# A change to a kernel

A Trainium2 kernel in raw Bass. Each change is traced through the code before it is run; then its result is given, and at the end why.

## The inputs

From the reference program:

~~~python
D_MODEL = 2048
BATCH = 1
SEQ = 512
DEPTH = 1
CTX_LEN = 256
GRID_W = 64
N_DIR = 2
D_MIX = D_MODEL
SSD_WIDTH = D_MIX // 2
GDN_WIDTH = D_MIX - SSD_WIDTH
SSD_HEAD_DIM = 64
SSD_HEADS = SSD_WIDTH // SSD_HEAD_DIM
SSD_GROUPS = 2
SSD_HEADS_PER_GROUP = SSD_HEADS // SSD_GROUPS
SSD_STATE = 128
SSD_CONV_DIM = SSD_WIDTH + 2 * SSD_GROUPS * SSD_STATE
GDN_HEAD_DIM = 128
GDN_HEADS = GDN_WIDTH // GDN_HEAD_DIM
GDN_CONV_DIM = 3 * GDN_WIDTH
CONV_K = 5
CHUNK = 128
EPS = 1e-6
OFF_XBC = D_MIX
OFF_DT = OFF_XBC + SSD_CONV_DIM
OFF_QKV = OFF_DT + N_DIR * SSD_HEADS
OFF_BETA = OFF_QKV + GDN_CONV_DIM
OFF_ALPHA = OFF_BETA + N_DIR * GDN_HEADS
IN_DIM = OFF_ALPHA + N_DIR * GDN_HEADS
DEPTH_2 = 2
N_MEM = 256
W_MEM = D_MODEL // 4
W_CONV = (D_MODEL - W_MEM) // 2
W_DIFF = D_MODEL - W_MEM - W_CONV
W_MIX = W_CONV + W_DIFF + W_MEM
CONV_GROUP_DIM = 128
CONV_GROUPS = W_CONV // CONV_GROUP_DIM
CONV_WIDTH = 3
DIFF_V_DIM = 128
DIFF_HALF_DIM = 64
MEM_HEAD_DIM = 128
def setup_inputs(seed=0):
    out = dict(first_inputs(seed))
    for name, value in second_inputs(seed + 1).items():
        if name != "x":
            out[name + "_2"] = value
    return out
def setup_inputs(seed=0):
    import zlib
    import numpy as np
    out = dict(_drawn_inputs(seed))
    spreads = {}
    factors = {'c_ctx': 3.634,
     'b_ada': 3.205,
     'conv_ssd_b': 5.177,
     'ssd_d': 3.224,
     'ssd_norm_w': 2.763,
     'gdn_norm_w': 4.775,
     'conv_b_2': 6.095,
     'diff_q_norm_g_2': 7.679,
     'diff_k_norm_g_2': 8.0,
     'lambda_k2_2': 5.373,
     'diff_head_norm_g_2': 7.5,
     'mem_norm_g_2': 8.0,
     'mem_q_norm_g_2': 8.0,
     'mem_k_norm_g_2': 8.0}
    for name, (base, spread) in spreads.items():
        noise = np.random.default_rng([zlib.crc32(name.encode()), seed]).standard_normal(out[name].shape)
        drawn = base * np.exp(spread * noise) if base else spread * noise
        out[name] = jnp.asarray(drawn.astype(out[name].dtype))
    for name, factor in factors.items():
        out[name] = (out[name] * factor).astype(out[name].dtype)
    return out
~~~

## The kernel

This version passes the check below. Parts that the changes do not touch are left out, as marked.

~~~python
import numpy as np
import concourse.bass as bass
from concourse import mybir
from contextlib import ExitStack
F32 = mybir.dt.float32
F32R = mybir.dt.float32r
BF16 = mybir.dt.bfloat16
ACT = mybir.ActivationFunctionType
ALU = mybir.AluOpType
AX = mybir.AxisListType
P = 128
D = 2048
KT = D // P
LAT, CTX = 512, 256
TOK = LAT + CTX
EPS = 1e-6
# ... lines 17 to 20 left out
XBC = SSD_W + 2 * SSD_G * SSD_N
OFF_XBC = D
# ... lines 23 to 31 left out
LAYERS = 2
W_CONV, W_DIFF, W_MEM = 768, 768, 512
IN2 = 4 * W_CONV + 4 * W_DIFF + 2 * W_MEM
MEMTOK = 256
DH, MH = W_DIFF // P, W_MEM // P
# ... lines 37 to 43 left out
def constants():
# ... lines 45 to 56 left out
    for d in range(2):
        for v in range(NLEVEL - 1):
# ... lines 59 to 63 left out
            for r in (slice(0, HALF), slice(HALF, P)):
# ... lines 65 to 70 left out
ROWS = [
    [("b_ada", 48), ("pre_norm_w", 16), ("post_norm_w", 16)],
# ... lines 73 to 77 left out
COL = {}
for _t, _rows in enumerate(ROWS):
    _at = 0
    for _name, _n in _rows:
        COL[_name] = _t * P + _at
        _at += _n
NMOD = 2 * KT
COL["mod"] = len(ROWS) * P
NCOL = COL["mod"] + 2 * NMOD
# ... lines 87 to 97 left out
    def sb(self, name, shape, dt=F32):
        return self.ctx.enter_context(self.nc.sbuf_tensor(f"{self.name}_{name}", shape, dt))
    def pb(self, name, n=512):
        return self.ctx.enter_context(self.nc.psum_tensor(f"{self.name}_{name}", [P, n], F32))
    def sem(self, name):
        self.sems.append(self.nc.alloc_semaphore(f"{self.name}_{name}"))
        return self.sems[-1]
def bc(ap, n, at):
    v = ap.unsqueeze(at)
    shape = list(v.shape)
    shape[at] = n
    return v.to_broadcast(shape)
def front_inputs(inp):
    def blocks(w, n):
        a = np.ascontiguousarray(w).reshape(KT // 2, 2, P, n, 512)
        return a.transpose(3, 0, 2, 1, 4).reshape(n, KT // 2, P, 1024)
    params = np.zeros((P, len(ROWS) * P), np.float32)
    for rows in ROWS:
        for name, n in rows:
            v = inp[name].reshape(-1)
            if name in ("diff_q_norm_g_2", "diff_k_norm_g_2"):
                v = np.concatenate([inp[name], inp[name]], axis=1).reshape(-1)
            params[:, COL[name]:COL[name] + n] = v.reshape(n, P).T
    cT = np.concatenate([inp["c"].reshape(KT, P), inp["c_ctx"].reshape(KT, P)]).T
    return {
        "w_ada": blocks(inp["w_ada"][0], 3 * D // 512),
        "w_kv": np.concatenate([blocks(w, 2 * W_MEM // 512) for w in inp["w_mem_kv_2"]]),
        "xT": np.concatenate([inp["x"][0], inp["ctx"][0]]).T,
        "memT": inp["mem_2"][0].T,
        "params": params,
# ... lines 128 to 173 stand in the diff
        row_ready, mod_turned = ph.sem("row_ready"), ph.sem("mod_turned")
        kv_taken = ph.sem("kv_taken")
# ... lines 176 to 181 stand in the diff
                def store_kv(r):
                    for j in range(2):
                        sp.wait_ge(kv_taken, 2 * r + j + 1)
                        row = r % 2 * 512 + j * 256
                        sp.dma_start(dr.mkvT[r // 2][row:row + 256, :].rearrange("(m p) t -> p m t", p=P),
# ... lines 187 to 204 stand in the diff
                    if i - DEEP in kv_at and kv_at[i - DEEP] < NK - 1:
# ... lines 206 to 238 stand in the diff
                                pe.wait_ge(m_lo, 4)
                            else:
                                pe.wait_ge(kv_taken, 2 * b)
                        pe.wait_ge(lo_d, split_no[i] + 1)
                        for k in range(UK):
                            kt = 2 * u + k
                            for m in range(4):
                                for n, (w, ut) in enumerate(((whi, u_hi), (whi, u_lo), (wlo, u_hi))):
# ... lines 247 to 258 stand in the diff
                        mm.then_inc(m_summed, 1)
                    if i == XVAR_AT - 1:
                        pe.wait_ge(x_added, KT)
                        pe.matmul(pst[0][:], ones[:], xsq[:, (KT - 1) % XBUF, 0:LAT], start=True, stop=True)
                        pe.matmul(pst[1][:, 0:CTX], ones[:], xsq[:, (KT - 1) % XBUF, LAT:TOK], start=True, stop=True).then_inc(x_summed, 1)
                for b in range(NB):
                    if b not in rows_at.values():
                        turn_rows(b)
            @block.scalar
            def _(act):
# ... lines 269 to 305 stand in the diff
                        if k >= XBUF:
                            act.wait_ge(x_added, k - XBUF + 2)
                        act.activation(xsq[:, k % XBUF, :], x_sb[:, k, :], ACT.Square).then_inc(x_squared, 1)
                    if i == XVAR_AT + 2:
                        act.wait_ge(var_ready, 1)
# ... lines 311 to 361 stand in the diff
                        if k:
                            dve.tensor_tensor(xsq[:, k % XBUF, :], xsq[:, k % XBUF, :], xsq[:, (k - 1) % XBUF, :], ALU.add)
                        dve.drain().then_inc(x_added, 1)
                    if i == XVAR_AT:
                        dve.wait_ge(x_summed, 1)
# ... lines 367 to 373 stand in the diff
                    if i in scale_at:
                        k = scale_at[i]
                        dve.tensor_tensor(x_sb[:, k, :], x_sb[:, k, :], rs[:], ALU.mult)
                    if i in take_at:
                        take(take_at[i])
                    if i in kv_at:
                        take_kv(kv_at[i])
# ... lines 381 to 399 stand in the diff
W_UK = 4
W_U = KT // W_UK
W_DEEP, W_LEAD = 5, 3
W_TILES = [("s", 0), ("B", 0), ("C", 0)] + [("x", n) for n in range(4)] + [("k", n) for n in range(8)] + [("B", 1), ("C", 1)] \
    + [("z", n) for n in range(4)] + [("x", n) for n in range(4, 8)] + [("v", n) for n in range(8)] + [("q", n) for n in range(2)] \
    + [("z", n) for n in range(4, 8)] + [("q", n) for n in range(2, 8)] + [("z", n) for n in range(8, 16)]
def in_units(w_in):
    w = np.ascontiguousarray(w_in[0])
    start = {"B": OFF_XBC + SSD_W, "C": OFF_XBC + SSD_W + SSD_G * SSD_N, "x": OFF_XBC,
             "q": OFF_QKV, "k": OFF_QKV + GDN_W, "v": OFF_QKV + 2 * GDN_W, "z": 0}
    out = np.zeros((len(W_TILES), W_U, P, W_UK * P), np.float32)
    for t, (kind, n) in enumerate(W_TILES):
        if kind == "s":
            cut = np.zeros((D, P), np.float32)
            cut[:, 0:BETA0] = w[:, OFF_DT:OFF_DT + BETA0]
            cut[:, BETA0:NSMALL] = w[:, OFF_BETA:OFF_BETA + NSMALL - BETA0]
# ... lines 416 to 423 left out
def project_and_scan(nc, dr, cols, c_lat, x, stage, w_loaded, wg, kv_stored, tq, ident):
    UK, DEEP, SLOTS, OB = W_UK, W_DEEP, 4, 3
# ... lines 426 to 428 left out
    LEAD = W_LEAD
    seq = unit_order()
    NU = len(seq)
    last = [seq.index((t, W_U - 1)) for t in range(len(W_TILES))]
# ... lines 433 to 468 left out
    def adds_before(i):
        return sum(1 for j, s in step_at.items() if s in off_no and j + 4 < i)
# ... lines 471 to 475 left out
    for q in range(D // 512):
        for kt in range(KT):
            gate_at[free.pop(0)] = (q, kt)
        gate_stored_at[max(gate_at) + 1 + DEEP] = q
        free = free[2:]
    gate_load_at = {i + DEEP - 1: q * KT + kt for i, (q, kt) in gate_at.items()}
    with Phase(nc, "proj") as ph:
        u_hi, u_lo = ph.sb("u_hi", [P, KT, TOK], F32R), ph.sb("u_lo", [P, KT, TOK], F32R)
        whi, wlo = ph.sb("whi", [P, SLOTS, UK, P], F32R), ph.sb("wlo", [P, SLOTS, UK, P], F32R)
# ... lines 485 to 511 left out
        def banks(t):
            if t == LEAD - 1:
                return s1, s2
            n = (t + 1) % 2 if t < LEAD else t % 2
            return lat[n], ctx[n]
        def user_before(t):
            return t - LEAD if t < LEAD + 2 else t - 2
        hi_ready, lo_ready, unit_done = ph.sem("hi_ready"), ph.sem("lo_ready"), ph.sem("unit_done")
# ... lines 520 to 524 left out
        turned, taken, cb_done, cb_taken = ph.sem("turned"), ph.sem("taken"), ph.sem("cb_done"), ph.sem("cb_taken")
# ... lines 526 to 532 left out
        def heads(ap):
            return bc(ap, SSD_P, 2)
# ... lines 535 to 547 left out
        def conv_cols(t, tap):
            kind, n = W_TILES[t]
            if kind in ("x", "B", "C"):
                ch = {"x": 0, "B": 8, "C": 10}[kind] + n
                w0, b0 = COL["conv_ssd_w"] + tap * (XBC // P) + ch, COL["conv_ssd_b"] + ch
                return cols[:, w0:w0 + 1], cols[:, b0:b0 + 1]
            w0 = COL["conv_gdn_w"] + tap * (3 * GDN_W // P) + {"q": 0, "k": 8, "v": 16}[kind] + n
            return cols[:, w0:w0 + 1], None
        def wait_target(eng, t):
            kind, n = W_TILES[t]
            if kind in ("B", "C"):
                if n:
                    eng.wait_ge(off_done, LCH * 2)
                    eng.wait_ge(turned, turn_no["b", 0, 1] + 1)
                    eng.wait_ge(cb_done, 1)
            elif kind == "z" and n < 8:
# ... lines 564 to 566 left out
            elif ob_no[t] >= OB:
# ... lines 568 to 570 left out
                else:
                    eng.wait_ge(turned, turn_no["x", W_TILES[o][1], 1] + 1)
        u_at = {3: range(2, 9), 4: range(9, 11), 5: range(11, 13), 6: range(13, 15), 7: range(15, 17), 8: range(17, 18)}
        with nc.Block() as block:
            @block.sync
            def _(sp):
# ... lines 577 to 587 left out
                def load_gate(j):
                    if j == 0:
                        for n in range(2):
                            sp.wait_ge(kv_stored[n], 16 * LAYERS * 2 * W_MEM // 512)
                    if j >= 2:
                        sp.wait_ge(g_used, j - 1)
                    q, kt = divmod(j, KT)
                    sp.dma_start(wg[:, j % 2, :], dr.w_ada[2 * D // 512 + q, kt // 2, :, kt % 2 * 512:(kt % 2 + 1) * 512]).then_inc(g_loaded[j % 2], 16)
                for i in range(NU + TAIL):
                    if DEEP <= i < NU:
                        sp.wait_ge(lo_ready, i - DEEP + 1)
                        sp.dma_start(stage[:, i % DEEP, :, :].rearrange("p k n -> p (k n)"), dr.in_units[seq[i][0], seq[i][1]])\
                            .then_inc(w_loaded[i % DEEP], 16)
# ... lines 601 to 641 left out
                sp.wait_ge(g_stored, 16 * D // 512)
            @block.gpsimd
            def _(pool):
# ... lines 645 to 653 left out
                def mask(n):
                    pool.wait_ge(e_loaded[n % 2], 32 * (n // 2 + 1))
                    for d in range(2):
                        op = pool.tensor_tensor(E[:, n % 2, d], E[:, n % 2, d], bc(neg[:, d, :], LCH, 1), ALU.add)
                    op.then_inc(e_masked, 1)
                def add_off(i):
# ... lines 660 to 663 left out
                    pool.tensor_tensor(y[:, c, :], y[:, c, :], tmp[:, n % 2, :], ALU.add).then_inc(y_added, 1)
                for g in range(SSD_G):
# ... lines 666 to 672 left out
                    if g:
                        pool.wait_ge(turned, turn_no["y", 4 * g - 1, 0] + 1)
# ... lines 675 to 685 left out
            def _(pe):
                def start_unit(i):
                    t, hu = seq[i]
                    if hu == 0 and t >= LEAD:
# ... lines 690 to 695 left out
                def products(i, k):
                    t, hu = seq[i]
                    kt = hu * UK + k
                    if t < LEAD:
                        pe.wait_ge(u_left, kt + 1)
                    for n, (w, ut) in enumerate(((whi, u_hi), (whi, u_lo), (wlo, u_hi))):
                        at = dict(start=(kt == n == 0), stop=(kt == KT - 1 and n == 2))
                        mm = pe.matmul(banks(t)[0][:], w[:, i % SLOTS, k, :], ut[:, kt, 0:LAT], **at)
                        if width(t) > LAT:
                            mm = pe.matmul(banks(t)[1][:, 0:CTX], w[:, i % SLOTS, k, :], ut[:, kt, LAT:TOK], **at)
                    return mm
                def turn(e):
# ... lines 708 to 718 left out
                    mm.then_inc(turned, 1)
# ... lines 720 to 753 left out
                def decay(i):
                    if i == 17:
                        pe.wait_ge(dec_d, 3)
                        pe.wait_ge(taps_done, conv_no[LEAD - 1] + 1)
# ... lines 758 to 786 left out
                for k in range(UK):
                    for n in range(LEAD):
                        mm = products(n, k)
                        if k == UK - 1:
                            mm.then_inc(unit_done, 1)
                for i in range(LEAD, NU):
# ... lines 793 to 795 left out
                    mm.then_inc(unit_done, 1)
                    between(i)
            @block.scalar
            def _(act):
                def split(i):
                    act.wait_ge(w_loaded[i % DEEP], 16 * (i // DEEP + 1))
                    if i >= SLOTS:
                        act.wait_ge(unit_done, i - SLOTS + 1)
                    act.activation(whi[:, i % SLOTS, :, :], stage[:, i % DEEP, :, :], ACT.Copy).then_inc(hi_ready, 1)
                def move_u(k):
                    m0 = COL["mod"]
# ... lines 807 to 810 left out
                def round_u(k):
                    act.wait_ge(moved, k + 1)
                    act.activation(u_hi[:, k, :], x[:, k, :], ACT.Copy).then_inc(u_rounded, 1)
                def evacuate(t):
                    kind, n = W_TILES[t]
                    act.wait_ge(unit_done, last[t] + 1)
# ... lines 817 to 836 left out
                def decay(i):
                    if i == 15:
# ... lines 839 to 843 left out
                        act.activation(ab, ab, ACT.Exp, scale=-1.0).then_inc(dec_a, 1)
                    if i == 17:
# ... lines 846 to 848 left out
                        act.activation(sg, lnu, ACT.Exp, scale=-1.0).then_inc(dec_a, 1)
# ... lines 850 to 876 left out
                for i in range(LEAD * W_U, NU + TAIL):
# ... lines 878 to 888 left out
                    if i in sum_at:
# ... lines 890 to 893 left out
                        act.activation(tmp[:, n % 2, :], zt[:, n % 4, :], ACT.Square).then_inc(squared, 1)
                    if i - 1 in norm_at:
                        act.wait_ge(var_ready, norm_at[i - 1] + 1)
                        act.activation(rsg, rsg, ACT.Sqrt).then_inc(root_ready, 1)
            @block.vector
            def _(dve):
                def split(i):
                    dve.wait_ge(hi_ready, i + 1)
                    dve.tensor_tensor(wlo[:, i % SLOTS, :, :], stage[:, i % DEEP, :, :], whi[:, i % SLOTS, :, :].bitcast(F32), ALU.subtract)\
                        .then_inc(lo_ready, 1)
                def left_u(k):
                    dve.wait_ge(u_rounded, k + 1)
                    dve.tensor_tensor(u_lo[:, k, :], x[:, k, :], u_hi[:, k, :].bitcast(F32), ALU.subtract).then_inc(u_left, 1)
# ... lines 907 to 921 left out
                def decay(i):
                    if i == 14:
                        dve.wait_ge(evacuated, 1)
                        dve.wait_ge(b_loaded, 64)
                        dve.tensor_scalar(xs, raw, bias[:, 0:1], None, ALU.add).then_inc(dec_d, 1)
# ... lines 927 to 974 left out
                def take(e):
                    kind, n, part = e
                    dve.wait_ge(turned, turn_no[e] + 1)
# ... lines 978 to 984 left out
                def step(s):
# ... lines 986 to 993 left out
                    if s in st_no:
# ... lines 995 to 998 left out
                        else:
                            dve.tensor_tensor(by_head(hs), by_head(hs), heads(tq[:, Q_ETOT, c, r0:r0 + HG]), ALU.mult)
                            dve.drain()
                            dve.tensor_tensor(hs, hs, s1[:], ALU.add).then_inc(h_ready, 1)
                def weights(n):
# ... lines 1004 to 1011 left out
                    dve.tensor_tensor(M[:, n % 2], E[:, n % 2, 0], E[:, n % 2, 1], ALU.add).then_inc(m_ready, 1)
                def add_head(n, i):
# ... lines 1014 to 1018 left out
                    dve.tensor_tensor(at, at, nb[:, 0:LCH * SSD_P].rearrange("p (c e) -> p c e", c=LCH), ALU.add).then_inc(y_ready, 1)
# ... lines 1020 to 1032 left out
                m0, w0 = COL["mod"] + KT, COL["pre_norm_w"]
# ... lines 1034 to 1046 left out
                for i in range(LEAD * W_U, NU + TAIL):
# ... lines 1048 to 1066 left out
                    if i in norm_at:
                        dve.wait_ge(summed, 4 * norm_at[i] + 4)
                        dve.tensor_scalar(rsg, s1[:], 1.0 / GW, EPS, ALU.mult, ALU.add).then_inc(var_ready, 1)
# ... lines 1070 to 1078 left out
def gdn(nc, dr, cols, tq, ident):
# ... lines 1080 to 1082 left out
    LV = NLEVEL - 1
# ... lines 1084 to 1086 left out
    SLOTS = range(1, LV)
# ... lines 1088 to 1131 left out
    with Phase(nc, "gdn") as ph:
# ... lines 1133 to 1150 left out
        PT, V, X, Y = ([ph.pb(f"{n}{d}") for d in range(2)] for n in ("PT", "V", "X", "Y"))
# ... lines 1152 to 1200 left out
        with nc.Block() as block:
            @block.sync
            def _(sp):
                def rows(src, i, at):
                    return src[at + i * GW:at + (i + 1) * GW, :].rearrange("(k p) t -> p k t", p=P)
                def load_ctx(i):
# ... lines 1207 to 1211 left out
                    sp.dma_start(kT[:, :, LAT:TOK], rows(dr.kvT, i, 0)[:, :, LAT:TOK]).then_inc(kc_loaded, 16)
# ... lines 1213 to 1217 left out
                def load_v(i):
                    if i:
                        sp.wait_ge(item_done, item_no[i - 1, "v", 2] + 1)
                    sp.dma_start(vT[:], rows(dr.kvT, i, GDN_W)).then_inc(v_loaded, 16)
                def load_lat(i):
# ... lines 1223 to 1232 left out
                    sp.dma_start(kT[:, :, 0:LAT], rows(dr.kvT, i, 0)[:, :, 0:LAT]).then_inc(kl_loaded, 16)
# ... lines 1234 to 1236 left out
                    sp.dma_start(qT[:], rows(dr.qT, i, 0)).then_inc(q_loaded, 16)
                def load_gate(i):
                    sp.dma_start(zT[:], rows(dr.zT, i, SSD_W)).then_inc(z_loaded, 16)
# ... lines 1240 to 1261 left out
            def _(pool):
# ... lines 1263 to 1278 left out
                def begin(s):
                    for d in range(2):
                        at = per_head(AT[:, d, s % 3, :])
                        pool.wait_ge(at_ready[d], s + 1)
                        pool.tensor_tensor(at, at, bc(ident[:], HG, 1), ALU.add).then_inc(a1_ready[d], 1)
# ... lines 1284 to 1453 left out
            def _(act):
# ... lines 1455 to 1485 left out
                def evacuate(d, s, v):
                    act.wait_ge(upd_done[d], s * NS + v)
                    act.activation(TU[:, d, s % 2, 0:BW], PT[d][:, BW:2 * BW], ACT.Copy).then_inc(ev_done[d], 1)
                    if v < NS:
                        act.activation(TU[:, d, s % 2, BW:2 * BW], V[d][:, 0:BW], ACT.Copy).then_inc(tb_ready[d], 1)
# ... lines 1491 to 1516 left out
                def square_ctx(i):
# ... lines 1518 to 1520 left out
                    act.activation(sk[:, :, 0:CTX], kT[:, :, LAT:TOK], ACT.Square).then_inc(kc_squared, 1)
                def root_ctx(i):
                    act.drain()
                    act.activation(sk[:, :, 0:CTX], sk[:, :, 0:CTX], ACT.Exp, scale=-0.5).then_inc(kc_root, 1)
# ... lines 1525 to 1531 left out
                def square_k(i, half):
                    act.wait_ge(kl_loaded, 16 * (i + 1))
                    act.wait_ge(kc_unit, i + 1)
                    act.activation(sk[:, PAIRS[half], :], kT[:, PAIRS[half], 0:LAT], ACT.Square).then_inc(kl_squared, 1)
                def square_q(i, half):
# ... lines 1537 to 1539 left out
                    act.activation(sq[:, PAIRS[half], :], qT[:, PAIRS[half], :], ACT.Square).then_inc(q_squared, 1)
                def root(t, half, sem):
                    act.drain()
                    act.activation(t[:, PAIRS[half], :], t[:, PAIRS[half], :], ACT.Exp, scale=-0.5).then_inc(sem, 1)
# ... lines 1544 to 1552 left out
                def root_o(i, first, last):
                    act.wait_ge(var_ready, i * LCH + last)
                    part = var[:, first * HG:last * HG]
                    act.activation(part, part, ACT.Sqrt).then_inc(std_ready, last - first)
# ... lines 1557 to 1634 left out
            def _(dve):
# ... lines 1636 to 1697 left out
                def turned(d, s):
# ... lines 1699 to 1707 left out
                def masked(d, s, v):
# ... lines 1709 to 1711 left out
                    dve.tensor_tensor(per_head(Q[:, d, :]), per_head(PT[d][:, 0:BW]), bc(level[:, d, v, :], HG, 1), ALU.mult).then_inc(q_ready[d], 1)
                def scan(d, s, part):
# ... lines 1714 to 1736 left out
                    if part == 3 and t < NCH - 1:
                        dve.wait_ge(y_done[d], s + 1)
                        dve.tensor_tensor(per_head(vp[:, d, :]), per_head(X[d][:]),
                                          bc(col(Q_BEND, i, c, d, 0, BETA0, HG), P, 2), ALU.mult).then_inc(vp_ready[d], 1)
# ... lines 1741 to 1748 left out
                    if part == 5 and lat:
                        dve.drain()
                        dve.wait_ge(av_done[d], lat_before(s) + 1)
                        dve.tensor_tensor(o[:, c, :], o[:, c, :], X[d][:], ALU.add).then_inc(o_done[d], 1)
# ... lines 1753 to 1827 left out
CT = W_CONV // P
# ... lines 1829 to 1837 left out
LEAD_TILES, LEAD_K = 4, 4
# ... lines 1839 to 1845 left out
NU = len(UNITS)
U_OUT = 2 * N_IN
UK = KT // 2
# ... lines 1849 to 1854 left out
def weight_units(w_in, w_out):
    out = np.empty((LAYERS, NU, P, UK * P), w_in.dtype)
    for l in range(LAYERS):
        w_y = w_out[l][Y_ROWS]
        for j, (t, half) in enumerate(UNITS):
            kind, n = TILES[t]
            if j < LEAD_UNITS:
                rows = w_in[l][half * LEAD_K * P:(half + 1) * LEAD_K * P]
# ... lines 1863 to 1869 left out
O_UNITS = [(0, 0), (1, 0), (0, 1), (1, 1)] + [(n, h) for n in range(2, KT) for h in range(2)]
NX = len(O_UNITS)
O_LAST = [max(g for g, (m, _) in enumerate(O_UNITS) if m == n) for n in range(KT)]
def out_units(w_out):
    parts = [w_out[0][h * UK * P:(h + 1) * UK * P, n * P:(n + 1) * P] for n, h in O_UNITS]
    return np.stack([part.reshape(UK, P, P).transpose(1, 0, 2).reshape(P, UK * P) for part in parts])
def layers(nc, dr, cols, c_lat, ident, rs, x, x_rs):
# ... lines 1877 to 1883 left out
    DEEP, SLOTS, LEAD = 4, 4, 3
# ... lines 1885 to 1894 left out
        for t, (kind, _) in enumerate(TILES):
# ... lines 1896 to 1902 left out
        at = [(7, "mk", 0), (11, "mk", 1)]
# ... lines 1904 to 1909 left out
        for beat, kind, n in sorted(at):
# ... lines 1911 to 1920 left out
        at = [(7, "mv", 0), (8, "mv", 1)]
# ... lines 1922 to 1925 left out
        for beat, kind, n in sorted(at):
# ... lines 1927 to 1936 left out
    with Phase(nc, "lay") as ph:
        stage = ph.sb("stage", [P, DEEP, UK, P])
        whi, wlo = ph.sb("whi", [P, SLOTS, UK, P], F32R), ph.sb("wlo", [P, SLOTS, UK, P], F32R)
        u_hi, u_lo = ph.sb("u_hi", [P, KT, LAT], F32R), ph.sb("u_lo", [P, KT, LAT], F32R)
# ... lines 1941 to 1950 left out
        PT = room[:, 5120:6144].rearrange("p (j k q) -> p j k q", j=2, k=LCH)
# ... lines 1952 to 1968 left out
        gain, eps = ph.sb("gain", [P, LAYERS]), ph.sb("eps", [P, 3])
        acc = [ph.pb(f"acc{j}") for j in range(2)]
        nb, sA, sB, tb, ob, om = (ph.pb(n) for n in ("nb", "sA", "sB", "tb", "ob", "om"))
        w_loaded = [ph.sem(f"w_loaded{j}") for j in range(DEEP)]
        hi_ready, lo_ready, unit_done = ph.sem("hi_ready"), ph.sem("lo_ready"), ph.sem("unit_done")
# ... lines 1974 to 1981 left out
        turned, taken, pv_done, y_taken, y_done = (ph.sem(n) for n in ("turned", "taken", "pv_done", "y_taken", "y_done"))
# ... lines 1983 to 2007 left out
        with nc.Block() as block:
# ... lines 2009 to 2096 left out
            def _(pe):
# ... lines 2098 to 2111 left out
                def products(i, k, fresh):
                    l, j = divmod(i, NU)
                    t, h = UNITS[j]
                    kt = h * UK + k
# ... lines 2116 to 2120 left out
                def lead(l):
# ... lines 2122 to 2124 left out
                    for part in range(KT // LEAD_K):
                        i = NU * l + 2 * part
                        pe.wait_ge(lo_ready, NX + i + 2)
                        for k in range(LEAD_K):
                            kt = part * LEAD_K + k
# ... lines 2130 to 2144 left out
                def out_products(g, k, fresh):
                    n, h = O_UNITS[g]
                    kt = h * UK + k
# ... lines 2148 to 2305 left out
            def _(act):
                def split(i):
# ... lines 2308 to 2363 left out
                def invert(e):
                    l, kind, n = norms[e]
                    scale, at = eps_of[kind]
# ... lines 2367 to 2499 left out
            def _(dve):
                def split(i):
# ... lines 2502 to 2508 left out
                def make_gamma():
                    dve.wait_ge(g_turned, 1)
                    b0, w0 = COL["b_ada"] + 2 * KT, COL["post_norm_w"]
# ... lines 2512 to 2551 left out
                def evacuate(l, t):
# ... lines 2553 to 2573 left out
                    if kind == "x":
# ... lines 2575 to 2577 left out
                        w0, b0 = COL["conv_w_2"] + 3 * l * CT + n, COL["conv_b_2"] + l * CT + n
# ... lines 2579 to 2606 left out
                def scale(e):
# ... lines 2608 to 2766 left out
def program(nc, dr):
    with Phase(nc, "all") as whole:
        cols = whole.sb("cols", [P, NCOL])
        ident = whole.sb("ident", [P, P])
# ... lines 2771 to 2790 left out
    arrays, dr = {}, {}
# ... lines 2792 to 2795 left out
        dr[name] = nc.dram_tensor(f"in_{name}_dram", a.shape, mybir.dt.from_np(a.dtype), kind="ExternalInput").ap()
# ... lines 2797 to 2799 left out
        dr[name] = nc.dram_tensor(f"{name}_dram", a.shape, F32, kind="ExternalInput").ap()
    for name, shape in SCRATCH.items():
        dr[name] = nc.dram_tensor(f"scr_{name}", shape, F32, kind="Internal").ap()
# ... lines 2803 to 2806 left out
~~~

## The check

Each version is built for the chip and then run in the instruction-level simulator with its race detector on. The run must end, and the outputs must be finite and agree with the reference within bounds. A version can fail by a data race, a semaphore race, a deadlock, NaN or inf, wrong values, a read of memory that it has not written, or a refusal by the build. The simulator fills memory that was never written with NaN and refuses most reads of bytes that still belong to an earlier tile.

## Change 1, to the kernel above

~~~diff
--- before.py
+++ after.py
@@ -128,46 +128,44 @@
         "cT": cT,
     }
 def front(nc, dr, cols, c_lat, ident, x_sb, rs, unit_stage, unit_loaded, obuf, kv_stored):
-    UK, UN, DEEP, SLOTS = 2, KT // 2, 6, 4
-    NB, NK, LEAD = 2 * D // 512, LAYERS * 2 * W_MEM // 512, 26
-    EVEN, LATE = "kakakakakakakakaaaa", "kakakakakakkk"
+    UK, UN, DEEP, SLOTS = 2, KT // 2, 8, 4
+    NB, NK, LEAD = 2 * D // 512, LAYERS * 2 * W_MEM // 512, 16
+    ORDER = "a" * LEAD + "k" * 10 + "kaaakaa" * 9 + "kaaa" + "kkk"
     units = {"a": iter([("a", b, u) for b in range(NB) for u in range(UN)]), "k": iter([("k", r, u) for r in range(NK) for u in range(UN)])}
-    seq = [next(units[kind]) for kind in "a" * LEAD + (NK - 1) * EVEN + LATE]
+    seq = [next(units[kind]) for kind in ORDER]
     NU = len(seq)
     assert NU == (NB + NK) * UN
-    PLAIN, XBUF = 2 * UN, 4
-    split = [i for i in range(NU) if i >= PLAIN]
+    XBUF, GROUPS = 4, 4
+    split = [i for i in range(NU) if seq[i][0] == "k"]
     split_no = {i: j for j, i in enumerate(split)}
     last_of = {(kind, b): i for i, (kind, b, u) in enumerate(seq) if u == UN - 1}
-    MEM_LOAD, MSQ_AT, MVAR_AT, MHI_AT = 1, 11, 16, 18
-    X_LOAD, XSQ_AT = 18, 31
+    MEM_LOAD, MSQ_AT = 1, 6
+    X_LOAD, XSQ_AT = LEAD + 1, LEAD + 14
     msq_at = {MSQ_AT + q: q for q in range(4)}
-    mhi_at = {MHI_AT + 2 * q: q for q in range(4)}
-    x_load_at = {X_LOAD + 4 * g: g for g in range(4)}
+    x_load_at = {X_LOAD + 3 * g: g for g in range(4)}
     xsq_at = {XSQ_AT + 2 * k: k for k in range(KT)}
     XVAR_AT = XSQ_AT + 2 * KT + 1
-    scale_at = {XVAR_AT + 6 + k: k for k in range(KT)}
-    rows_at = {last_of["a", b] + 5: b for b in range(NB) if last_of["a", b] + 5 < NU}
+    scale_at = {XVAR_AT + 4 + k: k for k in range(KT)}
     take_at = {last_of["a", b] + 2: b for b in range(NB) if last_of["a", b] + 2 < NU}
+    rows_at = {max(last_of["a", b] + 3, LEAD + b): b for b in range(NB) if last_of["a", b] + 3 < NU}
     kv_at = {last_of["k", r] + 2: r for r in range(NK) if last_of["k", r] + 2 < NU}
     with Phase(nc, "front") as ph:
         stage = ph.sb("stage", [P, DEEP, UK, 512])
         whi, wlo = ph.sb("whi", [P, SLOTS, UK, 512], F32R), ph.sb("wlo", [P, SLOTS, UK, 512], F32R)
         cact = ph.sb("cact", [P, 2 * KT])
-        cz = ph.sb("cz", [P, KT, 4])
-        c4, zero = ph.sb("c4", [P, KT, P], F32R), ph.sb("zero", [P, P])
-        rows = ph.sb("rows", [4, 2, 512])
+        c_wide = ph.sb("c_wide", [P, KT, P // GROUPS])
+        sel = ph.sb("sel", [P, 2])
+        rows = ph.sb("rows", [P, 2, 512])
         memT, msq, xsq = ph.sb("memT", [P, KT, MEMTOK]), ph.sb("msq", [P, 2, 4, MEMTOK]), ph.sb("xsq", [P, XBUF, TOK])
         u_hi, u_lo = ph.sb("u_hi", [P, KT, MEMTOK], F32R), ph.sb("u_lo", [P, KT, MEMTOK], F32R)
         mrs, ones = ph.sb("mrs", [P, MEMTOK]), ph.sb("ones", [P, P])
-        modc = ph.sb("modc", [P, 2 * 2 * KT])
         acc, pst, kvb = ([ph.pb(f"{n}{j}") for j in range(2)] for n in ("acc", "pst", "kvb"))
         turned, mst = ph.pb("turned"), ph.pb("mst")
         w_loaded = [ph.sem(f"w_loaded{j}") for j in range(DEEP)]
         hi_ready, lo_d, unit_done = (ph.sem(n) for n in ("hi_ready", "lo_d", "unit_done"))
         c_loaded, ones_loaded, cols_loaded, mem_loaded = (ph.sem(n) for n in ("c_loaded", "ones_loaded", "cols_loaded", "mem_loaded"))
         x_loaded = [ph.sem(f"x_loaded{g}") for g in range(4)]
-        act_done, c_zeroed, c_rounded, c_ready = (ph.sem(n) for n in ("act_done", "c_zeroed", "c_rounded", "c_ready"))
+        act_done, c_zeroed, c_placed, sel_ready = (ph.sem(n) for n in ("act_done", "c_zeroed", "c_placed", "sel_ready"))
         m_squared, m_summed, m_var, m_root, m_scaled, m_hi, m_lo = (
             ph.sem(n) for n in ("m_squared", "m_summed", "m_var", "m_root", "m_scaled", "m_hi", "m_lo"))
         x_squared, x_added, x_summed, var_ready, root_ready = (ph.sem(n) for n in ("x_squared", "x_added", "x_summed", "var_ready", "root_ready"))
@@ -176,6 +174,9 @@
         def gain(r, kt):
             at = COL["mem_norm_g_2"] + r // 2 * KT + kt
             return cols[:, at:at + 1]
+        def strip(kt):
+            n = P // GROUPS
+            return slice(kt % GROUPS * n, (kt % GROUPS + 1) * n)
         with nc.Block() as block:
             @block.sync
             def _(sp):
@@ -187,18 +188,20 @@
                                      obuf[:, j, :].rearrange("p (m t) -> p m t", m=2)).then_inc(kv_stored[j], 16)
                 sp.dma_start(cact[:], dr.cT).then_inc(c_loaded, 16)
                 for i, (kind, b, u) in enumerate(seq):
-                    if i >= DEEP + PLAIN:
-                        sp.wait_ge(lo_d, split_no[i - DEEP] + 1)
-                    elif i >= DEEP:
-                        sp.wait_ge(unit_done, i - DEEP + 1)
+                    if i >= DEEP:
+                        if i - DEEP in split_no:
+                            sp.wait_ge(lo_d, split_no[i - DEEP] + 1)
+                        else:
+                            sp.wait_ge(unit_done, i - DEEP + 1)
                     src = dr.w_ada[b, u] if kind == "a" else dr.w_kv[b, u]
                     sp.dma_start(stage[:, i % DEEP, :, :].rearrange("p k n -> p (k n)"), src).then_inc(w_loaded[i % DEEP], 16)
-                    if i == 1:
+                    if i == 0:
                         sp.dma_start(ident[:], dr.consts[:, C_ID:C_ID + P]).then_inc(ones_loaded, 16)
                         sp.dma_start(ones[:], dr.consts[:, C_ONES:C_ONES + P]).then_inc(ones_loaded, 16)
                         sp.dma_start(cols[:, 0:len(ROWS) * P], dr.params).then_inc(cols_loaded, 16)
                     if i == MEM_LOAD:
-                        sp.dma_start(memT[:], dr.memT.rearrange("(k p) t -> p k t", p=P)).then_inc(mem_loaded, 16)
+                        for q in range(4):
+                            sp.dma_start(memT[:, 4 * q:4 * q + 4, :], dr.memT.rearrange("(k p) t -> p k t", p=P)[:, 4 * q:4 * q + 4, :]).then_inc(mem_loaded, 16)
                     if i in x_load_at:
                         g = x_load_at[i]
                         sp.dma_start(x_sb[:, 4 * g:4 * g + 4, :], dr.xT.rearrange("(k p) t -> p k t", p=P)[:, 4 * g:4 * g + 4, :]).then_inc(x_loaded[g], 16)
@@ -206,33 +209,28 @@
                         store_kv(kv_at[i - DEEP])
                 for i, (t, h) in enumerate(unit_order()[:W_DEEP]):
                     sp.dma_start(unit_stage[:, i, :, :].rearrange("p k n -> p (k n)"), dr.in_units[t, h]).then_inc(unit_loaded[i], 16)
-                store_kv(NK - 1)
+                for r in range(NK):
+                    if r not in [q for i, q in kv_at.items() if i + DEEP < NU and q < NK - 1]:
+                        store_kv(r)
             @block.tensor
             def _(pe):
-                pe.wait_ge(c_zeroed, 1)
-                pe.wait_ge(c_rounded, 1)
+                pe.wait_ge(c_placed, 1)
                 def turn_rows(b):
                     pe.wait_ge(row_ready, b + 1)
+                    pe.wait_ge(sel_ready, 1)
                     for m in range(4):
-                        at = (4 * b + m) * 4
-                        mm = pe.transpose(turned[:, at:at + 4], rows[:, b % 2, m * P:(m + 1) * P], ident[0:4, 0:4])
+                        at = (4 * b + m) * 2
+                        mm = pe.matmul(turned[:, at:at + 2], rows[:, b % 2, m * P:(m + 1) * P], sel[:], start=True, stop=True)
                     mm.then_inc(mod_turned, 1)
                 for i, (kind, b, u) in enumerate(seq):
                     if kind == "a":
                         if u == 0 and b >= 2:
                             pe.wait_ge(row_ready, b - 1)
-                        if i < PLAIN:
-                            pe.wait_ge(w_loaded[i % DEEP], 16 * (i // DEEP + 1))
-                            for k in range(UK):
-                                mm = pe.matmul(acc[b % 2][0:4, :], cz[:, 2 * u + k, :], stage[:, i % DEEP, k, :],
-                                               start=(u == k == 0), stop=(u == UN - 1 and k == UK - 1))
-                        else:
-                            pe.wait_ge(c_ready, 1)
-                            pe.wait_ge(lo_d, split_no[i] + 1)
-                            for k in range(UK):
-                                for n, w in enumerate((whi, wlo)):
-                                    mm = pe.matmul(acc[b % 2][:], c4[:, 2 * u + k, :], w[:, split_no[i] % SLOTS, k, :],
-                                                   start=(u == k == n == 0), stop=(u == UN - 1 and k == UK - 1 and n == 1))
+                        pe.wait_ge(w_loaded[i % DEEP], 16 * (i // DEEP + 1))
+                        for k in range(UK):
+                            kt = 2 * u + k
+                            mm = pe.matmul(acc[b % 2][strip(kt), :], c_wide[:, kt, :], stage[:, i % DEEP, k, :],
+                                           start=(kt < GROUPS), stop=(kt >= KT - GROUPS))
                     else:
                         if u == 0:
                             if b == 0:
@@ -247,12 +245,12 @@
                                     mm = pe.matmul(kvb[m // 2][:, m % 2 * 256:(m % 2 + 1) * 256], w[:, split_no[i] % SLOTS, k, m * P:(m + 1) * P], ut[:, kt, :],
                                                    start=(kt == n == 0 and m % 2 == 0), stop=(kt == KT - 1 and n == 2), skip_group_check=True)
                     mm.then_inc(unit_done, 1)
-                    if i == 2:
-                        pe.wait_ge(ones_loaded, 32)
                     if i in rows_at:
                         turn_rows(rows_at[i])
                     if i in msq_at:
                         q = msq_at[i]
+                        if q == 0:
+                            pe.wait_ge(ones_loaded, 32)
                         pe.wait_ge(m_squared, q + 1)
                         for k in range(4):
                             mm = pe.matmul(mst[:, 0:MEMTOK], ones[:], msq[:, q % 2, k, :], start=(q == k == 0), stop=(q == k == 3))
@@ -269,37 +267,29 @@
                 act.wait_ge(c_loaded, 16)
                 act.activation(cact[:], cact[:], ACT.Silu).then_inc(act_done, 1)
                 act.wait_ge(act_done, 1)
+                act.wait_ge(c_zeroed, 1)
+                act.activation(c_wide[:, :, 0:2].rearrange("p k v -> p v k"), cact[:].rearrange("p (v k) -> p v k", v=2), ACT.Copy).then_inc(c_placed, 1)
                 act.activation(c_lat[:], cact[:, 0:KT], ACT.Copy)
-                act.wait_ge(c_zeroed, 1)
-                act.activation(cz[:, :, 0:2].rearrange("p k v -> p v k"), cact[:].rearrange("p (v k) -> p v k", v=2), ACT.Copy)
-                act.activation(c4[:, :, 0:2].rearrange("p k v -> p v k"), cact[:].rearrange("p (v k) -> p v k", v=2), ACT.Copy).then_inc(c_rounded, 1)
+                for q in range(4):
+                    act.wait_ge(mem_loaded, 64)
+                    if q >= 2:
+                        act.wait_ge(m_summed, q - 1)
+                    act.activation(msq[:, q % 2, :, :], memT[:, 4 * q:4 * q + 4, :], ACT.Square).then_inc(m_squared, 1)
+                act.wait_ge(m_var, 1)
+                act.activation(mrs[:], mrs[:], ACT.Sqrt).then_inc(m_root, 1)
+                for q in range(4):
+                    act.wait_ge(m_scaled, q + 1)
+                    act.activation(u_hi[:, 4 * q:4 * q + 4, :], memT[:, 4 * q:4 * q + 4, :], ACT.Copy).then_inc(m_hi, 1)
+                act.wait_ge(cols_loaded, 16)
                 for i, (kind, b, u) in enumerate(seq):
-                    if i >= PLAIN:
+                    if kind == "k":
                         j = split_no[i]
                         act.wait_ge(w_loaded[i % DEEP], 16 * (i // DEEP + 1))
                         if j >= SLOTS:
                             act.wait_ge(unit_done, split[j - SLOTS] + 1)
-                        if kind == "a":
-                            act.activation(whi[:, j % SLOTS, :, :], stage[:, i % DEEP, :, :], ACT.Copy).then_inc(hi_ready, 1)
-                        else:
-                            if b == u == 0:
-                                act.wait_ge(cols_loaded, 16)
-                            for k in range(UK):
-                                op = act.activation(whi[:, j % SLOTS, k, :], stage[:, i % DEEP, k, :], ACT.Copy, scale=gain(b, 2 * u + k))
-                            op.then_inc(hi_ready, 1)
-                    if i in msq_at:
-                        q = msq_at[i]
-                        act.wait_ge(mem_loaded, 16)
-                        if q >= 2:
-                            act.wait_ge(m_summed, q - 1)
-                        act.activation(msq[:, q % 2, :, :], memT[:, 4 * q:4 * q + 4, :], ACT.Square).then_inc(m_squared, 1)
-                    if i == MVAR_AT + 1:
-                        act.wait_ge(m_var, 1)
-                        act.activation(mrs[:], mrs[:], ACT.Sqrt).then_inc(m_root, 1)
-                    if i - 1 in mhi_at:
-                        q = mhi_at[i - 1]
-                        act.wait_ge(m_scaled, q + 1)
-                        act.activation(u_hi[:, 4 * q:4 * q + 4, :], memT[:, 4 * q:4 * q + 4, :], ACT.Copy).then_inc(m_hi, 1)
+                        for k in range(UK):
+                            op = act.activation(whi[:, j % SLOTS, k, :], stage[:, i % DEEP, k, :], ACT.Copy, scale=gain(b, 2 * u + k))
+                        op.then_inc(hi_ready, 1)
                     if i in xsq_at:
                         k = xsq_at[i]
                         act.wait_ge(x_loaded[k // 4], 16)
@@ -311,51 +301,42 @@
                         act.activation(rs[:], rs[:], ACT.Sqrt).then_inc(root_ready, 1)
             @block.vector
             def _(dve):
-                dve.memset(zero[:], 0.0)
-                dve.memset(cz[:], 0.0)
-                dve.drain()
-                dve.tensor_copy(c4[:], bc(zero[:], KT, 1))
+                dve.memset(c_wide[:], 0.0)
                 dve.drain().then_inc(c_zeroed, 1)
-                dve.wait_ge(c_rounded, 1)
-                dve.tensor_tensor(c4[:, :, 2:4].rearrange("p k v -> p v k"), cact[:].rearrange("p (v k) -> p v k", v=2),
-                                  c4[:, :, 0:2].rearrange("p k v -> p v k").bitcast(F32), ALU.subtract).then_inc(c_ready, 1)
                 def take(b):
                     dve.wait_ge(unit_done, last_of["a", b] + 1)
                     if b >= 2:
                         dve.wait_ge(mod_turned, b - 1)
-                    dve.tensor_copy(rows[:, b % 2, :], acc[b % 2][0:4, :]).then_inc(row_ready, 1)
+                    dve.tensor_copy(rows[:, b % 2, :], acc[b % 2][:]).then_inc(row_ready, 1)
                 def take_kv(r):
                     dve.wait_ge(unit_done, last_of["k", r] + 1)
                     for j in range(2):
                         if r:
                             dve.wait_ge(kv_stored[j], 16 * r)
                         dve.tensor_copy(obuf[:, j, :], kvb[j][:]).then_inc(kv_taken, 1)
+                dve.wait_ge(ones_loaded, 32)
+                dve.tensor_reduce(sel[:], ident[:].rearrange("p (g r) -> p r g", g=GROUPS)[:, 0:2, :], AX.X, ALU.add).then_inc(sel_ready, 1)
+                dve.wait_ge(m_summed, 4)
+                dve.tensor_scalar(mrs[:], mst[:, 0:MEMTOK], 1.0 / D, EPS, ALU.mult, ALU.add).then_inc(m_var, 1)
+                dve.wait_ge(m_root, 1)
+                dve.reciprocal(mrs[:], mrs[:])
+                dve.drain()
+                for q in range(5):
+                    if q < 4:
+                        dve.tensor_tensor(memT[:, 4 * q:4 * q + 4, :], memT[:, 4 * q:4 * q + 4, :], bc(mrs[:], 4, 1), ALU.mult).then_inc(m_scaled, 1)
+                    if q:
+                        dve.wait_ge(m_hi, q)
+                        at = slice(4 * q - 4, 4 * q)
+                        dve.tensor_tensor(u_lo[:, at, :], memT[:, at, :], u_hi[:, at, :].bitcast(F32), ALU.subtract).then_inc(m_lo, 1)
+                dve.wait_ge(cols_loaded, 16)
                 for i, (kind, b, u) in enumerate(seq):
-                    if i >= PLAIN:
+                    if kind == "k":
                         j = split_no[i]
                         dve.wait_ge(hi_ready, j + 1)
-                        if kind == "k":
-                            for k in range(UK):
-                                op = dve.scalar_tensor_tensor(out=wlo[:, j % SLOTS, k, :], in0=stage[:, i % DEEP, k, :], scalar=gain(b, 2 * u + k),
-                                                              in1=whi[:, j % SLOTS, k, :].bitcast(F32), op0=ALU.mult, op1=ALU.subtract)
-                        else:
-                            op = dve.tensor_tensor(wlo[:, j % SLOTS, :, :], stage[:, i % DEEP, :, :], whi[:, j % SLOTS, :, :].bitcast(F32), ALU.subtract)
+                        for k in range(UK):
+                            op = dve.scalar_tensor_tensor(out=wlo[:, j % SLOTS, k, :], in0=stage[:, i % DEEP, k, :], scalar=gain(b, 2 * u + k),
+                                                          in1=whi[:, j % SLOTS, k, :].bitcast(F32), op0=ALU.mult, op1=ALU.subtract)
                         op.then_inc(lo_d, 1)
-                    if i == MVAR_AT:
-                        dve.wait_ge(m_summed, 4)
-                        dve.tensor_scalar(mrs[:], mst[:, 0:MEMTOK], 1.0 / D, EPS, ALU.mult, ALU.add).then_inc(m_var, 1)
-                    if i == MHI_AT:
-                        dve.wait_ge(m_root, 1)
-                        dve.reciprocal(mrs[:], mrs[:])
-                        dve.drain()
-                    if i in mhi_at:
-                        q = mhi_at[i]
-                        dve.tensor_tensor(memT[:, 4 * q:4 * q + 4, :], memT[:, 4 * q:4 * q + 4, :], bc(mrs[:], 4, 1), ALU.mult).then_inc(m_scaled, 1)
-                    if i - 1 in mhi_at:
-                        q = mhi_at[i - 1]
-                        dve.wait_ge(m_hi, q + 1)
-                        dve.tensor_tensor(u_lo[:, 4 * q:4 * q + 4, :], memT[:, 4 * q:4 * q + 4, :], u_hi[:, 4 * q:4 * q + 4, :].bitcast(F32), ALU.subtract)\
-                            .then_inc(m_lo, 1)
                     if i - 2 in xsq_at:
                         k = xsq_at[i - 2]
                         dve.wait_ge(x_squared, k + 1)
@@ -367,7 +348,7 @@
                         for n, w in enumerate((LAT, CTX)):
                             op = dve.tensor_scalar(rs[:, LAT * n:LAT * n + w], pst[n][:, 0:w], 1.0 / D, EPS, ALU.mult, ALU.add)
                         op.then_inc(var_ready, 1)
-                    if i == XVAR_AT + 4:
+                    if i == XVAR_AT + 3:
                         dve.wait_ge(root_ready, 1)
                         dve.reciprocal(rs[:], rs[:])
                         dve.drain()
@@ -381,19 +362,13 @@
                 for b in range(NB):
                     if b not in take_at.values():
                         take(b)
-                dve.wait_ge(cols_loaded, 16)
-                dve.wait_ge(mod_turned, NB)
-                parts = turned[:, 0:4 * 2 * KT].rearrange("p (n h v) -> p h v n", h=2, v=2)
-                dve.tensor_copy(modc[:].rearrange("p (v n) -> p v n", v=2), parts[:, 0, :, :])
-                dve.drain()
-                b0, m0 = COL["b_ada"], COL["mod"]
-                dve.tensor_tensor(modc[:].rearrange("p (v n) -> p v n", v=2), modc[:].rearrange("p (v n) -> p v n", v=2), parts[:, 1, :, :], ALU.add)
-                dve.drain()
-                dve.tensor_tensor(cols[:, m0:m0 + 2 * NMOD].rearrange("p (v n) -> p v n", v=2),
-                                  modc[:].rearrange("p (v n) -> p v n", v=2), bc(cols[:, b0:b0 + NMOD], 2, 1), ALU.add)
                 for r in range(NK):
                     if r not in kv_at.values():
                         take_kv(r)
+                dve.wait_ge(mod_turned, NB)
+                b0, m0 = COL["b_ada"], COL["mod"]
+                dve.tensor_tensor(cols[:, m0:m0 + 2 * NMOD].rearrange("p (v n) -> p v n", v=2),
+                                  turned[:, 0:2 * NMOD].rearrange("p (n v) -> p v n", v=2), bc(cols[:, b0:b0 + NMOD], 2, 1), ALU.add)
 Q_NA, Q_EA, Q_ETOT, Q_DT, Q_DTEND = range(5)
 Q_BETA, Q_NEA, Q_BEND = Q_DT, Q_DT, Q_DTEND
 NQ = 5
~~~

### Trace

1. The hunks in order.
- Constants: `DEEP` 6→8, a new `ORDER`, `split` limited to "k" units, and changed positions in the tables `msq_at`, `x_load_at`, `xsq_at`, `scale_at`, `rows_at`.
- Buffers: `cz`, `c4`, `zero`, `modc` go; `c_wide` and `sel` arrive; `rows` becomes 128 partitions. Semaphores `c_rounded`, `c_ready` give way to `c_placed`, `sel_ready`. `strip` is added.
- SP: a kind-dependent stage wait, `memT` in four DMAs, constants loaded at i=0, and a final `store_kv` loop.
- PE: "a" products go to four strips of `acc`; `turn_rows` becomes a matmul with `sel`; the `ones_loaded` wait moves.
- ACT and DVE: the mem normalisation moves ahead of the unit loop; "a" splitting disappears; the tail writes `cols` straight from `turned`.

2. Does the order add up? "a": 16 + 9·5 + 3 = 64 = 8·8. "k": 10 + 18 + 1 + 3 = 32 = 4·8. `NU` = 96, as the assert demands. Positions: units 0–15 are a; 16–25 are k; cycle j starts at 26+7j; 89 is k; 90–92 are a; 93–95 are k. Last "a" units are 7, 15, 36, 48, 59, 70, 81, 92; last "k" units are 23, 44, 72, 95. So `take_at` is 9, 17, 38, 50, 61, 72, 83, 94; `rows_at` is 16, 18, 39, 51, 62, 73, 84, 95; `kv_at` is 25, 46, 74. No key collides, and only kv row 3 is left for the tails.

3. Can the strip products lose sums? `acc[b % 2][strip(kt), :]` with `c_wide[:, kt, :]` is K=128, M=32, N=512, output starting at partition 0, 32, 64 or 96. The Trainium skill's tensor engine page allows those column-tile starts. kt=0..3 start strips 0..3, kt=12..15 stop them. Four groups are open in one bank, but the PSUM page says that `first_mm` clears only the quadrants written, each here a full 32 partitions. kt=1's start leaves strip 0 alone, so kt=4 adds to kt=0. Different column tiles may share a bank. No sum is lost.

4. `c_wide` bytes: DVE does `memset(c_wide)`, then `drain().then_inc(c_zeroed, 1)`; ACT waits `c_zeroed` and writes columns 0:2 with `c_placed`; PE waits `c_placed`. `cact` is guarded by `c_loaded` and `act_done`. Columns 2..31 are zero, so all 128 rows of `acc` are written and finite.

5. Does `sel` recover the sum? `ident` viewed as r by g with g=4, r=32, sliced to r=0,1, reduces [P,2,4] to [P,2]: sel[p,r]=1 where p%32=r. The turn matmul has `rows` [128,128] stationary and `sel` [128,2] moving, all F32, giving [column, v] summed over the four strips. Output columns are (4b+m)·2, ending at 62–63, which is the 64 read as `turned[:, 0:2 * NMOD]`. Each turn is one start/stop matmul; a later start clears bits but not the data of earlier columns. The view "p (n v) -> p v n" has n=32, matching `bc(cols[:, b0:b0 + NMOD], 2, 1)`. DVE waits `ones_loaded` at 32 before the reduce; PE waits `sel_ready`.

6. Removed `ones_loaded` wait at i=2: the first PE read of `ones` is at i=6, where q is 0 and the wait stands. `ident` is no longer read by PE in this block. The four memT DMAs raise `mem_loaded` to 64, and its ACT reader waits for 64, so partial completions cannot satisfy it.

7. Mem preamble, deadlock question. ACT squares q=0,1, then needs `m_summed` 1, given by PE after unit 6; units 6–9 need only loads, since SP at i=8 waits `unit_done` 1. DVE waits `m_summed` 4 and gives `m_var`; ACT takes the root and gives `m_root`; DVE inverts and drains. Then DVE scales quarter 0, then quarter 1, and waits `m_hi` 1; ACT needs `m_scaled` 1. At q=4 only `m_hi` 4 is waited for. The chain advances. DVE's rewrite of `memT` follows all the squares through `m_summed`.

8. PE against DVE in the loop. PE at unit 16 needs `m_lo` 4 and `lo_d` 1, then `turn_rows(0)` needs `row_ready` 1, from DVE i=9. `turn_rows(1)` at 18 needs DVE's 17. The a-rows b=2..7 begin at 27, 38, 49, 60, 71, 83 and need `row_ready` 1..6, from DVE i=9, 17, 38, 50, 61, 72. `take(2)` at 38 needs `mod_turned` 1, from PE 16; `take(7)` at 94 needs 6, from PE 73. Both `rows` slots and both `acc` banks are released before reuse.

9. KV: row 1 begins at unit 24 and waits `kv_taken` 2, which DVE gives only at i=25. Does DVE reach 25 without PE 24? Its split j=9 needs ACT, which waits `unit_done` for split 5, unit 21; `take_kv(0)` needs unit 23. Yes. Rows 2 and 3 begin at 47 and 75 after DVE 46 and 74. SP stores rows 0, 1, 2 at i=33, 54, 82, having already loaded what DVE needs. Row 3 waits `kv_stored` 48 and is stored in the tail.

10. Stage reuse: i=8 waits `unit_done` 1. When i−8 is "k", SP waits `lo_d`, raised after DVE's last stage read, which itself followed ACT's `hi_ready`; PE reads only `whi`/`wlo` there. When i−8 is "a", PE was the only reader. With eight slots, `w_loaded` reaches 16·(i//8+1): 48 at i=16. One load per slot is in flight.

11. x path: ACT squares at 30..60, DVE adds at 32..62, PE sums after unit 62, DVE uses `x_summed` at 63, ACT takes the root at 65, DVE inverts at 66 and drains, scales at 67..82. ACT's buffer wait at k=4 is `x_added` 2, past the add that reads slot 0. The forward order holds.

12. Space: `stage` +8192, `c_wide` +2048, `sel` +8; `cz` −256, `c4` −8192, `zero` −512, `modc` −256: +1032 bytes. Front totals 142984: stage 32768, whi/wlo 32768, cact 128, c_wide 2048, sel 8, rows 4096, memT 16384, msq 8192, xsq 12288, u_hi/u_lo 32768, mrs 1024, ones 512. The outer buffers visible by use are x_sb 49152, rs 3072, unit_stage 10240, obuf 4096, ident 512, c_lat 64: 210120. `cols` is 2816 if `ROWS` has five tables: 212936 against about 208 KiB. That is tight, and the outer allocations and part of `ROWS` are left out, so no overflow can be asserted. PSUM stays at eight banks.

13. Tail: `mod_turned` 8 comes after PE's unit 95, and DVE's `take_kv(3)` needs only units and SP. The `cols` sum has one PSUM and one SBUF input; `cols_loaded` was waited for before the loop. Its output columns differ from those that `gain` reads.

14. Forecast: a pass. The riskiest new access is the four open strip groups in one `acc` bank, opened by `strip(kt)` with `start=(kt < GROUPS)`, one start per quadrant. What remains doubtful is the narrow SBUF margin.

Verdict before the run: it passes the check (chance of passing: 83 in 100).

### Result

The version passed the check. It also gave the right result on a Trainium2 chip.

## Why change 1 passed

A near version deadlocked:

~~~text
DeadlockException: Deadlock detected!
simulate(): machine quiescent with 12 timeline(s) still parked — deadlock:
  Core 0: DVE waits for PE, PE waits for DVE.
  Core 0: DVE is stuck at I-1552 (TensorScalarPtr, kernel.py:320): front_m_summed (Sem131) is 2 and must be >= 4. PE I-326 (Matmult, kernel.py:256) would add 1, but comes 8 instructions after I-317, where PE is stuck; 1 more instruction would add to it.
  Core 0: PE is stuck at I-317 (EventSemaphore, just before kernel.py:223): front_row_ready (Sem142) is 0 and must be >= 1. DVE I-1570 (TensorCopy, kernel.py:310) would add 1, but comes 12 instructions after I-1552, where DVE is stuck; 7 more instructions would add to it.
[cut]
~~~

From that version to this one:

~~~diff
--- before.py
+++ after.py
@@ -140,5 +140,5 @@
     split_no = {i: j for j, i in enumerate(split)}
     last_of = {(kind, b): i for i, (kind, b, u) in enumerate(seq) if u == UN - 1}
-    MEM_LOAD, MSQ_AT = 1, 8
+    MEM_LOAD, MSQ_AT = 1, 6
     X_LOAD, XSQ_AT = LEAD + 1, LEAD + 14
     msq_at = {MSQ_AT + q: q for q in range(4)}
@@ -148,5 +148,5 @@
     scale_at = {XVAR_AT + 4 + k: k for k in range(KT)}
     take_at = {last_of["a", b] + 2: b for b in range(NB) if last_of["a", b] + 2 < NU}
-    rows_at = {last_of["a", b] + 3: b for b in range(NB) if last_of["a", b] + 3 < NU}
+    rows_at = {max(last_of["a", b] + 3, LEAD + b): b for b in range(NB) if last_of["a", b] + 3 < NU}
     kv_at = {last_of["k", r] + 2: r for r in range(NK) if last_of["k", r] + 2 < NU}
     with Phase(nc, "front") as ph:
~~~

The tight place is the DVE preamble. All of it, including `dve.wait_ge(m_summed, 4)`, precedes the unit loop in which `take(0)` raises `row_ready`. PE must therefore finish all four `msq` products before it first waits in `turn_rows`. The code decides this: each engine runs its stream in program order, and a wait holds back everything behind it.

Here `MSQ_AT = 6` puts the products after units 6 to 9. No `turn_rows` stands among them: the old place of `turn_rows(0)`, 10, would already come after 9, and `max(last_of["a", b] + 3, LEAD + b)` moves it further back, to 16. DVE gets its 4, leaves the preamble, and `take(0)` at 9 supplies `row_ready` 1.

The near version had `MSQ_AT` 8 and `turn_rows(0)` at 10. The products fall at 8, 9, 10 and 11, and at 10 `if i in rows_at` runs before `if i in msq_at`. Two products were done, which is the message's `front_m_summed` of 2. PE I-317 waits for `front_row_ready` from DVE I-1570, behind I-1552, which waits for 4; PE I-326 would add the third, 8 instructions behind I-317.

Both edited lines break the cycle. By the code each would do so alone (8 to 11 before 16, or 6 to 9 before 10); neither alone was run.

The trace in hindsight. The forecast was right. Step 7 decided it: "units 6–9 need only loads" holds because step 2 puts the first `turn_rows` at 16, so `m_summed` reaches 4 with no `row_ready` wait ahead. Step 8 then supplies `row_ready` 1 from `take(0)` at 9. Step 14 named the strip groups as riskiest and not this ordering, which is where the near version broke.

Recounted: `take_at`, `rows_at` and `kv_at`, the +1032 bytes and the 142984 total all agree.

Step 12 rested on left-out lines for `ROWS` and the outer buffers; the build settles that the space fits. The right result on the chip supports the strip accumulation of step 3.

To carry over. When work is moved out of a unit loop into a preamble that must end before the loop starts, list every wait the partner engine meets before it has raised the preamble's last count, including the order of the branches within one trip. None of those waits may depend on an increment made inside the loop.
